# A change to a kernel

A Trainium2 kernel in Tile. Each change is traced through the code before it is run; then its result is given, and at the end why.

## The reference

~~~python
import jax, jax.numpy as jnp
from jax import lax
import numpy as np
D_MODEL = 1024
BATCH = 1
SEQ = 1024
DEPTH = 1
HGRN_WIDTH = D_MODEL
HGRN_HEADS = 8
HGRN_EXPAND = HGRN_WIDTH // HGRN_HEADS
HGRN_HEAD_V = HGRN_WIDTH // HGRN_HEADS
HGRN_FDIM = HGRN_HEADS * HGRN_EXPAND
GLA_HEADS = 4
GLA_KEY = D_MODEL // 2
GLA_VAL = D_MODEL
GLA_HEAD_K = GLA_KEY // GLA_HEADS
GLA_HEAD_V = GLA_VAL // GLA_HEADS
GLA_GATE_RANK = 16
GLA_GATE_TAU = 16.0
N_BRANCH = 2
CHUNK = 64
EPS = 1e-6
F_FLOOR = 1e-20
IN_SPLITS = (HGRN_FDIM, HGRN_FDIM, HGRN_WIDTH, HGRN_WIDTH,
             GLA_KEY, GLA_KEY, GLA_VAL, GLA_VAL,
             GLA_GATE_RANK,
             N_BRANCH * D_MODEL)
D_IN = sum(IN_SPLITS)
IN_OFFSETS = tuple(int(v) for v in np.cumsum(IN_SPLITS)[:-1])
kernel_name = "hybrid_hgrn2_gla_adaln"
def rms_norm(x, w):
    xf = x.astype(jnp.float32)
    y = xf * lax.rsqrt(jnp.mean(xf * xf, axis=-1, keepdims=True) + EPS)
    return (y * w.astype(jnp.float32)).astype(x.dtype)
def chunked_gated_linear_attention(q, k, v, log_a, scale):
    B, T, H, K = q.shape
    V = v.shape[-1]
    n = T // CHUNK
    f32 = jnp.float32
    def to_chunks(t):
        return t.astype(f32).reshape(B, n, CHUNK, H, t.shape[-1]).transpose(1, 0, 3, 2, 4)
    qc, kc, vc, gc = to_chunks(q * scale), to_chunks(k), to_chunks(v), to_chunks(log_a)
    causal = jnp.tril(jnp.ones((CHUNK, CHUNK), dtype=bool))[:, :, None]
    def step(S, inp):
        qi, ki, vi, gi = inp
        b = jnp.cumsum(gi, axis=2)
        o_inter = jnp.einsum('bhck,bhkv->bhcv', qi * jnp.exp(b), S)
        diff = b[:, :, :, None, :] - b[:, :, None, :, :]
        decay = jnp.where(causal, jnp.exp(jnp.minimum(diff, 0.0)), 0.0)
        scores = jnp.einsum('bhtk,bhsk,bhtsk->bhts', qi, ki, decay)
        o_intra = jnp.einsum('bhts,bhsv->bhtv', scores, vi)
        b_last = b[:, :, -1:, :]
        S_new = S * jnp.exp(b_last[:, :, 0, :])[..., None] + jnp.einsum(
            'bhsk,bhsv->bhkv', ki * jnp.exp(b_last - b), vi)
        return S_new, o_inter + o_intra
    S0 = jnp.zeros((B, H, K, V), f32)
    _, o = lax.scan(step, S0, (qc, kc, vc, gc))
    return o.transpose(1, 0, 3, 2, 4).reshape(B, T, H, V).astype(v.dtype)
def hgrn2_branch(hq, hf, hi, hz, lb, norm_w):
    B, T, _ = hq.shape
    q = jax.nn.silu(hq).reshape(B, T, HGRN_HEADS, HGRN_EXPAND)
    fr = hf.astype(jnp.float32).reshape(B, T, HGRN_HEADS, HGRN_EXPAND)
    lb = jnp.clip(lb.astype(jnp.float32), 0.0, 1.0).reshape(HGRN_HEADS, HGRN_EXPAND)
    f = lb + (1.0 - lb) * jax.nn.sigmoid(fr)
    log_f = jnp.log(jnp.maximum(f, F_FLOOR))
    k = (1.0 - lb) * jax.nn.sigmoid(-fr)
    v = hi.reshape(B, T, HGRN_HEADS, HGRN_HEAD_V)
    o = chunked_gated_linear_attention(q, k, v, log_f, 1.0)
    o = rms_norm(o.reshape(B, T, HGRN_WIDTH), norm_w)
    return o * jax.nn.silu(hz)
def gla_branch(gq, gk, gv, gz, ga, alpha_w, alpha_b, norm_w):
    B, T, _ = gq.shape
    q = gq.reshape(B, T, GLA_HEADS, GLA_HEAD_K)
    k = gk.reshape(B, T, GLA_HEADS, GLA_HEAD_K)
    v = gv.reshape(B, T, GLA_HEADS, GLA_HEAD_V)
    log_a = jax.nn.log_sigmoid((ga @ alpha_w + alpha_b).astype(jnp.float32)) / GLA_GATE_TAU
    log_a = log_a.reshape(B, T, GLA_HEADS, GLA_HEAD_K)
    o = chunked_gated_linear_attention(q, k, v, log_a, GLA_HEAD_K ** -0.5)
    o = rms_norm(o, norm_w)
    return o.reshape(B, T, GLA_VAL) * jax.nn.silu(gz)
def setup_inputs(seed: int = 0) -> dict:
    key = jax.random.key(seed)
    ks = jax.random.split(key, 16)
    f32 = jnp.float32
    nrm = lambda k, shape, s: jax.random.normal(k, shape, f32) * s
    return {
        "x": nrm(ks[0], (BATCH, SEQ, D_MODEL), 1.0),
        "c": nrm(ks[1], (BATCH, D_MODEL), 1.0),
        "ada_w": nrm(ks[2], (DEPTH, D_MODEL, 3 * D_MODEL), 0.5 * D_MODEL ** -0.5),
        "ada_b": nrm(ks[3], (DEPTH, 3 * D_MODEL), 0.01),
        "norm_w": 1.0 + nrm(ks[4], (DEPTH, D_MODEL), 0.02),
        "w_in": nrm(ks[5], (DEPTH, D_MODEL, D_IN), D_MODEL ** -0.5),
        "hgrn_lb_logits": nrm(ks[6], (DEPTH, HGRN_FDIM), 0.5),
        "hgrn_norm_w": 1.0 + nrm(ks[7], (DEPTH, HGRN_WIDTH), 0.02),
        "gla_alpha_w": nrm(ks[8], (DEPTH, GLA_GATE_RANK, GLA_KEY), GLA_GATE_RANK ** -0.5),
        "gla_alpha_b": nrm(ks[9], (DEPTH, GLA_KEY), 0.1),
        "gla_norm_w": 1.0 + nrm(ks[10], (DEPTH, GLA_HEAD_V), 0.02),
        "w_branch": nrm(ks[11], (DEPTH, N_BRANCH, HGRN_WIDTH, D_MODEL), HGRN_WIDTH ** -0.5),
        "w_out": nrm(ks[12], (DEPTH, D_MODEL, D_MODEL), D_MODEL ** -0.5),
        "final_norm_w": 1.0 + nrm(ks[13], (D_MODEL,), 0.02),
    }
def reference(x, c, ada_w, ada_b, norm_w, w_in, hgrn_lb_logits, hgrn_norm_w, gla_alpha_w,
              gla_alpha_b, gla_norm_w, w_branch, w_out, final_norm_w):
    B, T, _ = x.shape
    c_act = jax.nn.silu(c)
    p = jax.nn.softmax(hgrn_lb_logits.astype(jnp.float32), axis=0)
    lb_all = jnp.cumsum(p, axis=0) - p[0:1]
    for l in range(DEPTH):
        mod = c_act @ ada_w[l] + ada_b[l]
        shift, scale, gate = jnp.split(mod, 3, axis=-1)
        h = rms_norm(x, norm_w[l]) * (1.0 + scale[:, None, :]) + shift[:, None, :]
        proj = h @ w_in[l]
        hq, hf, hi, hz, gq, gk, gv, gz, ga, mg = jnp.split(proj, IN_OFFSETS, axis=-1)
        y_h = hgrn2_branch(hq, hf, hi, hz, lb_all[l], hgrn_norm_w[l])
        y_g = gla_branch(gq, gk, gv, gz, ga, gla_alpha_w[l], gla_alpha_b[l], gla_norm_w[l])
        u_h = y_h @ w_branch[l, 0]
        u_g = y_g @ w_branch[l, 1]
        mg = jax.nn.sigmoid(mg.reshape(B, T, N_BRANCH, D_MODEL))
        merged = mg[:, :, 0] * u_h + mg[:, :, 1] * u_g
        x = x + gate[:, None, :] * (merged @ w_out[l])
    return rms_norm(x, final_norm_w)
_drawn_inputs = setup_inputs
def setup_inputs(seed=0):
    import zlib
    import numpy as np
    out = dict(_drawn_inputs(seed))
    spreads = {}
    factors = {'ada_b': 8.0,
     'norm_w': 8.0,
     'hgrn_norm_w': 8.0,
     'gla_alpha_b': 8.0,
     'gla_norm_w': 8.0,
     'final_norm_w': 2.741}
    for name, (base, spread) in spreads.items():
        noise = np.random.default_rng([zlib.crc32(name.encode()), seed]).standard_normal(out[name].shape)
        drawn = base * np.exp(spread * noise) if base else spread * noise
        out[name] = __import__('jax').numpy.asarray(drawn.astype(out[name].dtype))
    for name, factor in factors.items():
        out[name] = (out[name] * factor).astype(out[name].dtype)
    return out
~~~

## The kernel

This version passes the check below. Parts that the changes do not touch are left out, as marked.

~~~python
from collections import deque
from contextlib import ExitStack
import concourse.bass as bass
import concourse.tile as tile
from concourse import mybir
from concourse.masks import make_identity
from concourse._compat import with_exitstack
F32 = mybir.dt.float32
F32R = mybir.dt.float32r
I32 = mybir.dt.int32
AF = mybir.ActivationFunctionType
ALU = mybir.AluOpType
P = 128
D = 1024
T = 1024
KT = D // P
NCH = T // P
EPS = 1e-6
F_FLOOR = 1e-20
TAU = 16.0
C_HQ, C_HF, C_HI, C_HZ = 0, 1024, 2048, 3072
C_GQ, C_GK, C_GV, C_GZ, C_GA, C_MG = 4096, 4608, 5120, 6144, 7168, 7184
N_SLOTS = 46
class Slots:
    def __init__(self, pool, n):
        self.pool = pool
        self.free_list = deque(range(n))
        self.owner = {}
        self.serial = 0
        self.low = n
    def get(self, shape, dtype=F32):
        if not self.free_list:
            self.dump()
        i = self.free_list.popleft()
        self.low = min(self.low, len(self.free_list))
        self.serial += 1
        t = self.pool.tile([P] + list(shape), dtype, tag=f"s{i}", name=f"b{self.serial}")
        import sys; self.owner[id(t)] = (i, t, f'{sys._getframe(1).f_code.co_name}:{sys._getframe(1).f_lineno}')
        return t
# ... lines 40 to 42 left out
    def free(self, *tiles):
        for t in tiles:
            i, _, _ = self.owner.pop(id(t))
            self.free_list.append(i)
@with_exitstack
def hybrid_trunk_kernel(
    ctx: ExitStack,
    tc: tile.TileContext,
    x, c, ada_w, ada_b, norm_w, w_in, lb_logits, hgrn_norm_w,
    alpha_w, alpha_b, gla_norm_w, w_branch, w_out, final_norm_w,
    out,
):
    nc = tc.nc
    x2, o2 = x[0], out[0]
    w_in2 = w_in[0]
    cp = ctx.enter_context(tc.tile_pool(name="const", bufs=1))
    sp = ctx.enter_context(tc.tile_pool(name="slots", bufs=1))
    dp = ctx.enter_context(tc.tile_pool(name="dram", bufs=1, space=bass.MemoryType.DRAM))
    ps_d = ctx.enter_context(tc.tile_pool(name="ps_d", bufs=2, space=bass.MemoryType.PSUM))
    ps_s = ctx.enter_context(tc.tile_pool(name="ps_s", bufs=1, space=bass.MemoryType.PSUM))
    ps_m = ctx.enter_context(tc.tile_pool(name="ps_m", bufs=2, space=bass.MemoryType.PSUM))
    S = Slots(sp, N_SLOTS)
    cnt = [0]
    def dtile():
        cnt[0] += 1
        return ps_d.tile([P, T], F32, tag="d", name=f"pd{cnt[0]}")
    def mtile():
        cnt[0] += 1
        return ps_m.tile([P, 512], F32, tag="m", name=f"pm{cnt[0]}")
    sc_ps = ps_s.tile([P, T], F32, name="sc_ps")
    ident = cp.tile([P, P], F32, name="ident")
    make_identity(nc, ident)
    ones = cp.tile([P, P], F32, name="ones")
    nc.gpsimd.memset(ones, 1.0)
# ... lines 77 to 106 stand in the diff
    ssx = cp.tile([P, NCH], F32, name="ssx")
    rsx = cp.tile([P, NCH], F32, name="rsx")
    modv = cp.tile([P, 2, KT], F32, name="modv")
    amul = cp.tile([P, KT], F32, name="amul")
    def split(src, hi=None, lo=None):
        if hi is None:
            hi = S.get(list(src.shape[1:]), F32R)
            lo = S.get(list(src.shape[1:]), F32R)
        nc.scalar.copy(hi, src)
# ... lines 116 to 142 stand in the diff
        nc.scalar.activation(b, b, AF.Identity, bias=modv[:, 0, d:d + 1], scale=amul[:, d:d + 1])
        split(b, h_hi[d][:, sl], h_lo[d][:, sl])
    def load_mod(d0, nd):
        kq = 4 // nd
        parts = []
        for kk in range(KT // kq):
            b = S.get([kq, 2, nd * P])
            for half in range(2):
                c0 = half * D + d0 * P
                nc.sync.dma_start(b[:, :, half, :], ada_w[0, kk * kq * P:(kk + 1) * kq * P, c0:c0 + nd * P].rearrange(
                    "(k p) f -> p k f", p=P))
            parts.append(b)
# ... lines 155 to 161 stand in the diff
                nc.vector.tensor_scalar_mul(acc, src, cs[:, k:k + 1])
            else:
                nc.vector.scalar_tensor_tensor(acc, src, cs[:, k:k + 1], acc, ALU.mult, ALU.add)
        pm = mtile()
        for half in range(2):
            for i in range(nd):
                o = pm[:, half * nd + i:half * nd + i + 1]
                for k in range(on_pe):
# ... lines 170 to 176 stand in the diff
                                       vec[:, R_NW + d0:R_NW + d0 + nd], ALU.add, ALU.mult)
    NG = 6
    wa_hi = [S.get([2, 512], F32R) for _ in range(4)]
# ... lines 180 to 182 left out
    def wg(part, k, f):
        wa, wb = ((wa_hi, wb_hi), (wa_lo, wb_lo))[part]
        if f < 4:
# ... lines 186 to 198 stand in the diff
    def qk_out(f, half, ps):
        dst = qk_t[f][:, half * 512:half * 512 + 512]
        if f < 4:
            nc.scalar.activation(dst, ps, AF.Copy, scale=P ** -0.5)
        else:
            nc.vector.tensor_copy(dst, ps)
    def make_ga(half):
        pg = mtile()
        nc.vector.memset(pg, 0.0)
        for r in range(2):
            for j in range(4):
                d = r * 4 + j
                nc.tensor.matmul(pg[32 * j:32 * j + 16, :], wga[:, d, :], hT[half, d // 2][:, d % 2, :],
                                 start=(r == 0), stop=(r == 1))
        nc.scalar.copy(ga4[:, half * 512:half * 512 + 512], pg)
        S.free(*[hT[half, i] for i in range(4)])
    blocks = [(0, 1), (1, 1), (2, 2), (4, 2), (6, 2)]
    mods, raws = {}, {}
    def loads(bi):
        d0, nd = blocks[bi]
        mods[bi] = load_mod(d0, nd)
        for k in range(d0, d0 + nd):
# ... lines 221 to 227 stand in the diff
    for bi, (d0, nd) in enumerate(blocks):
# ... lines 229 to 241 stand in the diff
                                     start=(d == 0 and n == 0), stop=(d == KT - 1 and n == 2))
    ga4, aw4 = S.get([T]), S.get([512])
    nc.gpsimd.memset(aw4, 0.0)
    for j in range(4):
        nc.gpsimd.dma_start(aw4[32 * j:32 * j + 16, :], alpha_w[0])
    make_ga(0)
# ... lines 248 to 257 stand in the diff
            if f % 2 == 0:
                pd = dtile()
            ps = pd[:, (f % 2) * 512:(f % 2) * 512 + 512]
            for d in range(KT):
# ... lines 262 to 268 stand in the diff
    oml = cp.tile([P, 8], F32, name="oml")
# ... lines 270 to 275 stand in the diff
        nc.scalar.activation(lb, lb, AF.Exp)
        nc.vector.tensor_copy(lsm, lb)
        nc.vector.reciprocal(lsm, lsm)
        nc.vector.tensor_mul(lb, lb, lsm)
        nc.vector.tensor_sub(lb, lb, lb)
        nc.vector.tensor_scalar(lb, lb, 0.0, 1.0, ALU.max, ALU.min)
        nc.vector.tensor_scalar(oml, lb, -1.0, 1.0, ALU.mult, ALU.add)
    eye32 = cp.tile([P, 32], F32, name="eye32")
    nc.gpsimd.tensor_add(eye32, ident[:, 0:32], ident[:, 32:64])
    nc.gpsimd.tensor_add(eye32, eye32, ident[:, 64:96])
    nc.gpsimd.tensor_add(eye32, eye32, ident[:, 96:128])
# ... lines 287 to 293 left out
    for n in (1, 4):
        m = cp.tile([P, 8 // n, 6, n], F32, name=f"mask{n}")
# ... lines 296 to 301 left out
    m = cp.tile([P, 1, 16], F32, name="mask16")
    nc.gpsimd.memset(m, 1.0)
    band(m[0:32], 16, 32, 1, 0)
# ... lines 305 to 314 stand in the diff
        raw = S.get([KT, P])
        nc.sync.dma_start(raw[:, :, 0:w], src.rearrange("(k p) f -> p k f", p=P))
        return raw, w
    def split_feat(lw):
        raw, w = lw
        hi = S.get([KT, P], F32R)
        lo = S.get([KT, P], F32R)
        split(raw[:, :, 0:w], hi[:, :, 0:w], lo[:, :, 0:w])
        S.free(raw)
        return hi, lo
    def mm_feat(wt, rhs, ps, w=P):
        hi, lo = wt
        r_hi, r_lo = rhs
        for k in range(KT):
            n = 0
            for a, b in ((hi, r_hi), (hi, r_lo), (lo, r_hi)):
                for th in range(2):
                    nc.tensor.matmul(ps[0:w, th * 512:(th + 1) * 512], a[:, k, 0:w],
                                     b[k][:, th * 512:(th + 1) * 512],
                                     start=(k == 0 and n == 0), stop=(k == KT - 1 and n == 2))
                n += 1
            yield
    class Feat:
        raws, parts = 1, 2
        def __init__(self, src, rhs, done, w=P):
            self.src, self.rhs, self.done, self.w = src, rhs, done, w
        def load(self):
            self.lw = load_feat(self.src, self.w)
        def prep(self):
            self.wt = split_feat(self.lw)
        def run(self):
            ps = dtile()
            yield from mm_feat(self.wt, self.rhs(), ps, self.w)
            S.free(*self.wt)
            self.done(ps)
    class Vblk:
        raws, parts = 2, 4
        def __init__(self, col, done):
            self.col, self.done = col, done
        def load(self):
            self.raw = []
            for kk in range(2):
                b = S.get([4, 256])
                nc.sync.dma_start(b, w_in2[kk * 512:(kk + 1) * 512, self.col:self.col + 256].rearrange(
                    "(k p) f -> p k f", p=P))
                self.raw.append(b)
        def prep(self):
            self.wt = []
            for b in self.raw:
                hi = S.get([4, 256], F32R)
                lo = S.get([4, 256], F32R)
                split(b, hi, lo)
                self.wt.append((hi, lo))
                S.free(b)
        def run(self):
            v = [S.get([4, 256]) for _ in range(2)]
            for g in range(2):
                ps = dtile()
                for i in range(4):
                    t = g * 4 + i
                    for k in range(KT):
                        hi, lo = self.wt[k // 4]
                        lh, ll = h_hi[k][:, t * P:(t + 1) * P], h_lo[k][:, t * P:(t + 1) * P]
                        o = ps[:, i * 256:(i + 1) * 256]
                        nc.tensor.matmul(o, lh, hi[:, k % 4, :], start=(k == 0), stop=False)
                        nc.tensor.matmul(o, lh, lo[:, k % 4, :], start=False, stop=False)
                        nc.tensor.matmul(o, ll, hi[:, k % 4, :], start=False, stop=(k == KT - 1))
                        if k % 4 == 3:
                            yield
                nc.scalar.copy(v[g].rearrange("p a b -> p (a b)"), ps)
            for hi, lo in self.wt:
                S.free(hi, lo)
            self.done(v)
    rhs_h = lambda: (h_hi, h_lo)
    def attention(q, k, f, v, vo, V, post):
        nvh = V // P
# ... lines 391 to 449 left out
        for c0 in range(0, 1):
            for g in range(2):
                pg = px[:, g:16:2]
# ... lines 453 to 463 left out
        for n in (16, 32, 64):
# ... lines 465 to 495 left out
            elif n == 32:
                for hf in range(2):
                    nc.scalar.copy(scT[64 * hf:64 * hf + 32, :, 64 * hf + 32:64 * hf + 64],
                                   sc_ps[64 * hf:64 * hf + 32, 0:256].rearrange("p (c t) -> p c t", c=NCH))
            else:
                nc.scalar.copy(scT[0:64, :, 64:128], sc_ps[0:64, 512:1024].rearrange("p (c t) -> p c t", c=NCH))
            yield 2.5 if n == 16 else 2
        kT = S.get([NCH, P])
        for g in range(2):
            nt = 4 if g == 0 else 3
            pt = mtile()
            for i in range(nt):
                ch = g * 4 + i
                nc.tensor.transpose(pt[:, i * P:(i + 1) * P], k[:, ch * P:(ch + 1) * P], ident)
            nc.scalar.copy(kT[:, g * 4:g * 4 + nt, :].rearrange("p c s -> p (c s)"), pt[:, 0:nt * P])
        S.free(k)
        yield 1.5
        per = 512 // V
        spp = 1024 // V
        st = [S.get([1024]) for _ in range((7 + spp - 1) // spp)]
        def state(ch):
            return st[(ch - 1) // spp][:, ((ch - 1) % spp) * V:((ch - 1) % spp + 1) * V]
# ... lines 518 to 520 left out
        while ch < NCH - 1:
            g = min(per, NCH - 1 - ch)
            pu = mtile()
            for i in range(g):
                nc.tensor.matmul(pu[:, i * V:(i + 1) * V], kT[:, ch + i, :], vch(ch + i), start=True, stop=True)
            for i in range(g):
# ... lines 527 to 529 left out
                else:
                    nc.vector.scalar_tensor_tensor(state(ch + i + 1), state(ch + i), cur[:, ch + i:ch + i + 1], u,
                                                   ALU.mult, ALU.add)
# ... lines 533 to 540 stand in the diff
                    o = po[:, i * P:(i + 1) * P]
                    nc.tensor.matmul(o, vch(ch)[:, vh * P:(vh + 1) * P], scT[:, ch, :], start=True, stop=(ch == 0))
                    if ch:
                        nc.tensor.matmul(o, state(ch)[:, vh * P:(vh + 1) * P], q[:, ch * P:(ch + 1) * P],
                                         start=False, stop=True)
                post(vh, half, po)
                yield 1.5
        S.free(q, *st)
    class Stream:
        def __init__(self):
            self.jobs = []
            self.loaded = self.prepped = 0
            self.side = deque()
        def ahead(self, i, loads, preps):
# ... lines 555 to 567 stand in the diff
        def go(self, loads=2, preps=1):
            for i, job in enumerate(self.jobs):
                self.ahead(i, loads, 0)
                for u, _ in enumerate(job.run()):
                    if u == 3:
                        self.ahead(i, loads, preps)
                    self.weave(1)
            self.jobs_done()
# ... lines 576 to 590 left out
    stream = Stream()
    J = stream.jobs
    y_g = [None] * 8
# ... lines 594 to 599 stand in the diff
                pz = mtile()
                nc.tensor.matmul(pz, aw4[:, h * P:(h + 1) * P], ga4[:, th * 512:(th + 1) * 512],
                                 start=True, stop=True)
                nc.scalar.activation(zb[:, th * 512:(th + 1) * 512], pz, AF.Identity,
                                     bias=vec[:, R_AB + h:R_AB + h + 1])
            nc.vector.tensor_scalar_min(m, zb, 0.0)
            nc.vector.scalar_tensor_tensor(zb, m, 2.0, zb, ALU.mult, ALU.subtract)
            nc.scalar.activation(zb, zb, AF.Exp)
            nc.scalar.activation(zb, zb, AF.Ln, bias=one_t)
            nc.vector.tensor_sub(m, m, zb)
# ... lines 610 to 617 stand in the diff
        def f(ps):
            s = S.get([T])
            nc.scalar.activation(s, ps, AF.Sigmoid)
# ... lines 621 to 623 left out
    def gla_attention(h):
        qk = g_state
        v = qk.pop(("v", h))
        g = {}
# ... lines 628 to 644 stand in the diff
            sl = slice(half * 512, half * 512 + 512)
            pn = mtile()
            nc.tensor.matmul(pn, ones, sq[0][:, sl], start=True, stop=True)
            nc.scalar.activation(rst[:, sl], pn, AF.Sqrt, bias=eps_t, scale=1.0 / 256)
        for half in range(4):
            sl = slice(half * 256, half * 256 + 256)
            nc.vector.reciprocal(rst[:, sl], rst[:, sl])
            for vh in range(2):
                nc.vector.tensor_mul(g[vh][:, sl], g[vh][:, sl], rst[:, sl])
            yield 1.5
        for vh in range(2):
            y_g[2 * h + vh] = g[vh]
        S.free(*sq.values())
    def gla_k_done(h):
        def f(ps):
            t = S.get([T])
# ... lines 661 to 665 left out
    def start_side(gen, wait=1):
        stream.side.append([gen, wait])
    class First:
        raws, parts = 0, 0
        def load(self):
            pass
        def prep(self):
            pass
        def run(self):
            pz = first_group()
            for i, _ in enumerate(pz):
                if i == 2:
                    make_ga(1)
                    start_side(alpha_side())
                yield
    J.append(First())
    for h in range(4):
# ... lines 683 to 689 left out
        J.append(Vblk(C_GV + h * 256, v_done))
    gate1 = {}
    t1 = [None] * 8
    def mg_done(store, d):
        def f(ps):
            s = S.get([T])
# ... lines 696 to 698 left out
    def split_y(src, hi, lo):
        for i in range(8):
            if hi[i] is None and src[i] is not None:
                hi[i], lo[i] = split(src[i])
                S.free(src[i])
                src[i] = None
    def rhs_yg():
        while stream.side:
            for _ in stream.side.popleft()[0]:
# ... lines 708 to 711 left out
    t1_dram = dp.tile([KT - KEEP, P, T], F32, name="t1_dram")
    def ug_done(d):
        def f(ps):
            s = gate1.pop(d)
            nc.vector.tensor_mul(s, s, ps)
            if d >= KEEP:
                nc.gpsimd.dma_start(t1_dram[d - KEEP], s)
                S.free(s)
            else:
                t1[d] = s
# ... lines 722 to 734 stand in the diff
    ssq = [None]
    def hq_done(h):
        return silu_done(h_state, ("q", h))
    def hf_done(h):
        def fn(ps):
            f, k = S.get([T]), S.get([T])
            nc.scalar.activation(f, ps, AF.Sigmoid)
            nc.scalar.activation(k, ps, AF.Sigmoid, scale=-1.0)
            nc.vector.tensor_scalar(f, f, oml[:, h:h + 1], lb[:, h:h + 1], ALU.mult, ALU.add)
# ... lines 744 to 748 left out
    def hgrn_attention(h):
        st = h_state
        v = st[("v", h // 2)]
        y = [None]
# ... lines 753 to 767 stand in the diff
        else:
            nc.gpsimd.tensor_add(ssq[0], ssq[0], sq[0])
            S.free(sq[0])
    for h in range(8):
# ... lines 772 to 777 stand in the diff
        def z_done(ps, h=h):
            silu_done(h_state, ("z", h))(ps)
            start_side(hgrn_attention(h))
        J.append(Feat(col(C_HZ + h * P), rhs_h, z_done))
    gate0 = {}
    m_hi, m_lo = [None] * 8, [None] * 8
    mg32 = [None] * 8
    rst_h = [None]
    def rhs_yh():
        while stream.side:
            for _ in stream.side.popleft()[0]:
                pass
        split_y(y_h, yh_hi, yh_lo)
        if rst_h[0] is None:
            rst_h[0] = S.get([T])
            for half in range(2):
                sl = slice(half * 512, half * 512 + 512)
                pn = mtile()
                nc.tensor.matmul(pn, ones, ssq[0][:, sl], start=True, stop=True)
                nc.scalar.activation(rst_h[0][:, sl], pn, AF.Sqrt, bias=eps_t, scale=1.0 / D)
            for i in range(4):
                sl = slice(i * 256, i * 256 + 256)
                nc.vector.reciprocal(rst_h[0][:, sl], rst_h[0][:, sl])
            S.free(ssq[0])
        return yh_hi, yh_lo
    mg0_left = [8]
    def mg0_done(d):
        def f(ps):
            mg_done(gate0, d)(ps)
            mg0_left[0] -= 1
            if mg0_left[0] == 0:
                S.free(*h_hi, *h_lo)
        return f
    def uh_done(d):
        def f(ps):
            s = gate0.pop(d)
            if d + 1 >= KEEP and d + 1 < KT:
                t1[d + 1] = S.get([T])
# ... lines 816 to 819 left out
            S.free(t1[d])
            mg32[d] = s
            if mg0_left[0] == 0:
                split_y(mg32, m_hi, m_lo)
# ... lines 824 to 895 stand in the diff
def kernel(**inputs):
    import numpy as _np
# ... lines 898 to 903 left out
    for name in _INS:
        a = _np.ascontiguousarray(inputs[name])
        arrays[f"in_{name}_dram"] = a
        args.append(nc.dram_tensor(f"in_{name}_dram", a.shape, _mybir.dt.from_np(a.dtype), kind="ExternalInput").ap())
    for i, (shape, dtype) in enumerate(_OUTS):
        dt = _mybir.dt.from_np(_np.dtype(dtype))
        args.append(nc.dram_tensor(f"out_{i}_dram", shape, dt, kind="ExternalOutput").ap())
# ... lines 911 to 915 left out
~~~

## The check

Each version is built for the chip and then run in the instruction-level simulator with its race detector on. The run must end, and the outputs must be finite and agree with the reference within bounds. A version can fail by a data race, a semaphore race, a deadlock, NaN or inf, wrong values, a read of memory that it has not written, or a refusal by the build. The simulator fills memory that was never written with NaN and refuses most reads of bytes that still belong to an earlier tile. Tile gives a tile its slot at its first write; tiles of one tag take their slots in the order in which the code first writes them, while other ready work may be reordered; a deadlock over slots is found when the kernel is built.

## Change 1, to the kernel above

~~~diff
--- before.py
+++ after.py
@@ -77,30 +77,39 @@
     eps_t = cp.tile([P, 1], F32, name="eps_t")
     nc.gpsimd.memset(eps_t, EPS)
     one_t = ones[:, 0:1]
-    rows = cp.tile([64, P], F32, name="rows")
-    R_SH, R_SC, R_NW, R_LB, R_HN, R_AB, R_GN, R_C = 0, 8, 16, 24, 32, 40, 44, 46
-    nrow = 54
-    def row_load(r0, src, n):
-        nc.gpsimd.dma_start(rows[r0:r0 + n, :], src.rearrange("(r p) -> r p", p=P))
-    row_load(R_C, c[0], 8)
-    row_load(R_SH, ada_b[0, 0:2 * D], 16)
-    row_load(R_NW, norm_w[0], 8)
-    row_load(R_LB, lb_logits[0], 8)
-    row_load(R_HN, hgrn_norm_w[0], 8)
-    row_load(R_AB, alpha_b[0], 4)
-    row_load(R_GN, gla_norm_w[0], 2)
+    R_C, R_SH, R_SC, R_NW = 0, 8, 16, 24
+    R_LB, R_HN, R_AB, R_GN = 32, 40, 48, 52
+    rows_a = cp.tile([32, P], F32, name="rows_a")
+    rows_b = cp.tile([22, P], F32, name="rows_b")
+    vec = cp.tile([P, 54], F32, name="vec")
+    def row_load(eng, dst, src):
+        eng.dma_start(dst, src.rearrange("(r p) -> r p", p=P))
+    row_load(nc.scalar, rows_a[0:8, :], c[0])
+    row_load(nc.scalar, rows_a[8:24, :], ada_b[0, 0:2 * D])
+    row_load(nc.scalar, rows_a[24:32, :], norm_w[0])
+    row_load(nc.gpsimd, rows_b[0:8, :], lb_logits[0])
+    row_load(nc.gpsimd, rows_b[8:16, :], hgrn_norm_w[0])
+    row_load(nc.gpsimd, rows_b[16:20, :], alpha_b[0])
+    row_load(nc.gpsimd, rows_b[20:22, :], gla_norm_w[0])
     def load_x(t):
         b = S.get([D])
         nc.sync.dma_start(b, x2[t * P:(t + 1) * P, :])
         return b
     x_t = [load_x(t) for t in range(4)]
     pv = mtile()
-    nc.tensor.transpose(pv[:, 0:nrow], rows[0:nrow, :], ident[0:nrow, 0:nrow])
-    vec = cp.tile([P, nrow], F32, name="vec")
-    nc.vector.tensor_copy(vec, pv[:, 0:nrow])
+    nc.tensor.transpose(pv[:, 0:32], rows_a, ident[0:32, 0:32])
+    nc.vector.tensor_copy(vec[:, 0:32], pv[:, 0:32])
     cs = cp.tile([P, KT], F32, name="cs")
     nc.scalar.activation(cs, vec[:, R_C:R_C + 8], AF.Sigmoid)
     nc.vector.tensor_mul(cs, cs, vec[:, R_C:R_C + 8])
+    warm = cp.tile([P, 1], F32, name="warm")
+    nc.scalar.activation(warm, cs[:, 0:1], AF.Square)
+    nc.scalar.activation(warm, warm, AF.Sqrt)
+    scT = cp.tile([P, NCH, P], F32, name="scT")
+    blk = cp.tile([P, NCH, 32], F32, name="blk")
+    xb = cp.tile([P, 32, 80], F32, name="xb")
+    scT_f = scT.rearrange("p c t -> p (c t)")
+    xb_f = xb.rearrange("p b c -> p (b c)")
     h_hi = [S.get([T], F32R) for _ in range(KT)]
     h_lo = [S.get([T], F32R) for _ in range(KT)]
     hT = {}
@@ -116,27 +125,37 @@
         nc.vector.tensor_sub(lo, src, hi.bitcast(F32))
         return hi, lo
     def norm_x(half, xs):
+        t0 = half * 4
         for i, xt in enumerate(xs):
-            t = half * 4 + i
+            acc = ssx[:, t0 + i:t0 + i + 1]
             junk = S.get([D])
-            nc.scalar.activation(junk, xt, AF.Square, accum_out=ssx[:, t:t + 1])
+            if i % 2:
+                nc.vector.scalar_tensor_tensor(junk, xt, 1.0, xt, ALU.mult, ALU.mult, accum_out=acc)
+            else:
+                nc.scalar.activation(junk, xt, AF.Square, accum_out=acc)
             S.free(junk)
-            nc.scalar.activation(rsx[:, t:t + 1], ssx[:, t:t + 1], AF.Sqrt, bias=eps_t, scale=1.0 / D)
-            nc.vector.reciprocal(rsx[:, t:t + 1], rsx[:, t:t + 1])
-            nc.vector.tensor_scalar_mul(xt, xt, rsx[:, t:t + 1])
-    def transpose_x(half, xs):
-        for d in range(KT):
-            if d % 2 == 0:
-                hT[half, d // 2] = S.get([2, 512])
-            pt = mtile() if half == 0 or d % 2 == 0 else mtile()
-            for i in range(4):
-                nc.tensor.transpose(pt[:, i * P:(i + 1) * P], xs[i][:, d * P:(d + 1) * P], ident)
-            dst = hT[half, d // 2][:, d % 2, :]
-            if d % 2:
-                nc.vector.tensor_copy(dst, pt)
+        rs = rsx[:, t0:t0 + 4]
+        nc.scalar.activation(rs, ssx[:, t0:t0 + 4], AF.Sqrt, bias=eps_t, scale=1.0 / D)
+        nc.vector.reciprocal(rs, rs)
+        for i, xt in enumerate(xs):
+            r = rsx[:, t0 + i:t0 + i + 1]
+            if i % 2:
+                nc.scalar.activation(xt, xt, AF.Copy, scale=r)
             else:
-                nc.scalar.copy(dst, pt)
-        S.free(*xs)
+                nc.vector.tensor_scalar_mul(xt, xt, r)
+    def transpose_x(half, xs, d):
+        if d % 2 == 0:
+            hT[half, d // 2] = S.get([2, 512])
+        pt = mtile()
+        for i in range(4):
+            nc.tensor.transpose(pt[:, i * P:(i + 1) * P], xs[i][:, d * P:(d + 1) * P], ident)
+        dst = hT[half, d // 2][:, d % 2, :]
+        if d % 2:
+            nc.vector.tensor_copy(dst, pt)
+        else:
+            nc.scalar.copy(dst, pt)
+        if d == KT - 1:
+            S.free(*xs)
     def make_h(half, d):
         b = hT[half, d // 2][:, d % 2, :]
         sl = slice(half * 512, half * 512 + 512)
@@ -155,7 +174,7 @@
         return parts
     def make_mod(d0, nd, parts, on_pe):
         kq = 4 // nd
-        acc = S.get([2, nd * P])
+        acc = scT_f[:, (d0 // 2 % 2) * 512:(d0 // 2 % 2) * 512 + 2 * nd * P].rearrange("p (a f) -> p a f", a=2)
         for k in range(on_pe, KT):
             src = parts[k // kq][:, k % kq]
             if k == on_pe:
@@ -170,7 +189,7 @@
                     nc.tensor.matmul(o, parts[k // kq][:, k % kq, half, i * P:(i + 1) * P], cs[:, k:k + 1],
                                      start=(k == 0), stop=False)
                 nc.tensor.matmul(o, acc[:, half, i * P:(i + 1) * P], one_t, start=(on_pe == 0), stop=True)
-        S.free(acc, *parts)
+        S.free(*parts)
         nc.vector.tensor_add(modv[:, :, d0:d0 + nd], pm[:, 0:2 * nd].rearrange("p (a b) -> p a b", a=2),
                              vec[:, R_SH:R_SH + 16].rearrange("p (a b) -> p a b", a=2)[:, :, d0:d0 + nd])
         nc.vector.scalar_tensor_tensor(amul[:, d0:d0 + nd], modv[:, 1, d0:d0 + nd], 1.0,
@@ -186,13 +205,12 @@
             return wa[k // 2][:, k % 2, f * P:(f + 1) * P]
         return wb[k // 4][:, k % 4, (f - 4) * P:(f - 3) * P]
     def load_wg(k):
-        raw = S.get([NG * P])
+        raw = xb_f[:, (k % 3) * 768:(k % 3) * 768 + 768]
         nc.sync.dma_start(raw, w_in[0, k * P:(k + 1) * P, C_GQ:C_GQ + NG * P])
         return raw
     def prep_wg(k, raw):
         split(raw[:, 0:512], wa_hi[k // 2][:, k % 2, :], wa_lo[k // 2][:, k % 2, :])
         split(raw[:, 512:768], wb_hi[k // 4][:, k % 4, :], wb_lo[k // 4][:, k % 4, :])
-        S.free(raw)
     g_state = {}
     wga = cp.tile([P, KT, 16], F32, name="wga")
     nc.gpsimd.dma_start(wga, w_in[0, :, C_GA:C_GA + 16].rearrange("(k p) f -> p k f", p=P))
@@ -221,7 +239,9 @@
             raws[k] = load_wg(k)
     loads(0)
     norm_x(0, x_t)
-    transpose_x(0, x_t)
+    make_mod(0, 1, mods.pop(0), 4)
+    transpose_x(0, x_t, 0)
+    transpose_x(0, x_t, 1)
     acc0 = [dtile(), dtile()]
     accs = [acc0[f // 2][:, (f % 2) * 512:(f % 2) * 512 + 512] for f in range(4)]
     accs += [sc_ps[:, 0:512], sc_ps[:, 512:1024]]
@@ -229,13 +249,16 @@
         if bi + 1 < len(blocks):
             loads(bi + 1)
         else:
-            x_t = [load_x(t) for t in range(4, 8)]
-        make_mod(d0, nd, mods.pop(bi), 4 if bi == 0 else 1)
+            x_t2 = [load_x(t) for t in range(4, 8)]
+        if bi:
+            make_mod(d0, nd, mods.pop(bi), 0)
         for d in range(d0, d0 + nd):
             make_h(0, d)
             prep_wg(d, raws.pop(d))
+            if d + 2 < KT:
+                transpose_x(0, x_t, d + 2)
             if d == KT - 1:
-                norm_x(1, x_t)
+                norm_x(1, x_t2)
             for f in range(NG):
                 for n, (a, b) in enumerate(((0, h_hi), (1, h_hi), (0, h_lo))):
                     nc.tensor.matmul(accs[f], wg(a, d, f), b[d][:, 0:512],
@@ -248,10 +271,9 @@
     qk_t = [S.get([T]) for _ in range(NG)]
     for f in range(NG):
         g_state[("q", f) if f < 4 else ("k", f - 4)] = qk_t[f]
-    transpose_x(1, x_t)
-    for f in range(NG):
         qk_out(f, 0, accs[f])
     for d in range(KT):
+        transpose_x(1, x_t2, d)
         make_h(1, d)
     def first_group():
         for f in range(NG):
@@ -262,7 +284,8 @@
                 for n, (a, b) in enumerate(((0, h_hi), (1, h_hi), (0, h_lo))):
                     nc.tensor.matmul(ps, wg(a, d, f), b[d][:, 512:1024],
                                      start=(d == 0 and n == 0), stop=(d == KT - 1 and n == 2))
-                yield
+                if d % 2:
+                    yield
             qk_out(f, 1, ps)
         S.free(*wa_hi, *wa_lo, *wb_hi, *wb_lo)
     lb = cp.tile([P, 8], F32, name="lb")
@@ -270,6 +293,9 @@
     lmx = cp.tile([P, 8], F32, name="lmx")
     lsm = cp.tile([P, 8], F32, name="lsm")
     def lower_bound():
+        pv = mtile()
+        tc.keep_in_program_order(nc.tensor.transpose(pv[:, 0:22], rows_b, ident[0:22, 0:22]))
+        nc.vector.tensor_copy(vec[:, 32:54], pv[:, 0:22])
         logit = vec[:, R_LB:R_LB + 8]
         nc.vector.tensor_copy(lmx, logit)
         nc.vector.tensor_sub(lb, logit, lmx)
@@ -305,10 +331,7 @@
     for qd in range(1, 4):
         nc.gpsimd.tensor_copy(m[32 * qd:32 * qd + 32], m[0:32])
     masks[16] = m.bitcast(I32)
-    scT = cp.tile([P, NCH, P], F32, name="scT")
     nc.gpsimd.memset(scT, 0.0)
-    blk = cp.tile([P, NCH, 32], F32, name="blk")
-    xb = cp.tile([P, 32, 80], F32, name="xb")
     tots = [cp.tile([P, 376], F32, name=f"tot{i}") for i in range(2)]
     head_no = [0]
     def load_feat(src, w=P):
@@ -533,8 +556,8 @@
             ch += g
             yield 1.5
         S.free(kT)
-        for half in range(2):
-            for vh in range(nvh):
+        for vh in range(nvh):
+            for half in range(2):
                 po = mtile()
                 for i in range(4):
                     ch = half * 4 + i
@@ -555,13 +578,13 @@
             room = lambda: len(S.free_list)
             while self.loaded < min(len(self.jobs), i + 1 + loads):
                 job = self.jobs[self.loaded]
-                if self.loaded > i and room() < job.raws + 1:
+                if self.loaded > i and room() < job.raws + 4:
                     break
                 job.load()
                 self.loaded += 1
             while self.prepped < min(self.loaded, i + 1 + preps):
                 job = self.jobs[self.prepped]
-                if self.prepped > i and room() < job.parts:
+                if self.prepped > i and room() < job.parts + 1:
                     break
                 job.prep()
                 self.prepped += 1
@@ -594,6 +617,7 @@
     yg_hi, yg_lo = [None] * 8, [None] * 8
     alphas = {}
     def alpha_side():
+        lower_bound()
         for h in range(4):
             zb, m = S.get([T]), S.get([T])
             for th in range(2):
@@ -610,8 +634,6 @@
             nc.scalar.activation(m, m, AF.Exp, scale=1.0 / TAU)
             S.free(zb)
             alphas[h] = m
-            if h == 0:
-                lower_bound()
             yield 4
         S.free(ga4, aw4)
     def silu_done(store, key):
@@ -628,17 +650,15 @@
         sq = {}
         def post(vh, half, po):
             if half == 0:
-                g[vh] = S.get([T])
+                g[vh] = qk.pop(("z", h, vh))
                 sq[vh] = S.get([T])
             sl = slice(half * 512, half * 512 + 512)
             nc.scalar.activation(sq[vh][:, sl], po, AF.Square)
             nc.vector.scalar_tensor_tensor(g[vh][:, sl], po, vec[:, R_GN + vh:R_GN + vh + 1],
-                                           qk[("z", h, vh)][:, sl], ALU.mult, ALU.mult)
+                                           g[vh][:, sl], ALU.mult, ALU.mult)
         yield from attention(qk.pop(("q", h)), qk.pop(("k", h)), alphas[h], v, 0, 256, post)
         S.free(*v)
         nc.gpsimd.tensor_add(sq[0], sq[0], sq[1])
-        for vh in range(2):
-            S.free(qk.pop(("z", h, vh)))
         yield 2.5
         rst = sq[1]
         for half in range(2):
@@ -722,13 +742,34 @@
             if d == 7:
                 S.free(*yg_hi, *yg_lo)
         return f
-    LOOK = 3
+    LOOK = 4
     for d in range(LOOK):
         J.append(Feat(col(C_MG + D + d * P), rhs_h, mg_done(gate1, d)))
     for d in range(8):
         J.append(Feat(w_branch[0, 1, :, d * P:(d + 1) * P], rhs_yg, ug_done(d)))
         if d + LOOK < 8:
             J.append(Feat(col(C_MG + D + (d + LOOK) * P), rhs_h, mg_done(gate1, d + LOOK)))
+    gate_b = [None]
+    def gate_side():
+        gacc, gbias = S.get([D]), S.get([D])
+        nc.sync.dma_start(gbias[0:1, :], ada_b[0:1, 2 * D:3 * D])
+        for k in range(KT):
+            b = S.get([D])
+            nc.sync.dma_start(b, ada_w[0, k * P:(k + 1) * P, 2 * D:3 * D])
+            if k == 0:
+                nc.vector.tensor_scalar_mul(gacc, b, cs[:, 0:1])
+            else:
+                nc.vector.scalar_tensor_tensor(gacc, b, cs[:, k:k + 1], gacc, ALU.mult, ALU.add)
+            S.free(b)
+            yield 1
+        gate_b[0] = S.get([D])
+        for half in range(2):
+            sl = slice(half * 512, half * 512 + 512)
+            pg = mtile()
+            nc.tensor.matmul(pg, ones, gacc[:, sl], start=True, stop=False)
+            nc.tensor.matmul(pg, ones[0:1, :], gbias[0:1, sl], start=False, stop=True)
+            nc.scalar.copy(gate_b[0][:, sl], pg)
+        S.free(gacc, gbias)
     h_state = {}
     y_h = [None] * 8
     yh_hi, yh_lo = [None] * 8, [None] * 8
@@ -753,15 +794,14 @@
         sq = [None]
         def post(vh, half, po):
             if half == 0:
-                y[0], sq[0] = S.get([T]), S.get([T])
+                y[0], sq[0] = st.pop(("z", h)), S.get([T])
             sl = slice(half * 512, half * 512 + 512)
             nc.scalar.activation(sq[0][:, sl], po, AF.Square)
             nc.vector.scalar_tensor_tensor(y[0][:, sl], po, vec[:, R_HN + h:R_HN + h + 1],
-                                           st[("z", h)][:, sl], ALU.mult, ALU.mult)
+                                           y[0][:, sl], ALU.mult, ALU.mult)
         yield from attention(st.pop(("q", h)), st.pop(("k", h)), st.pop(("f", h)), v, (h % 2) * P, P, post)
         if h % 2:
             S.free(*v)
-        S.free(st.pop(("z", h)))
         y_h[h] = y[0]
         if ssq[0] is None:
             ssq[0] = sq[0]
@@ -772,6 +812,8 @@
         if h % 2 == 0:
             def v_done2(v, h=h):
                 h_state[("v", h // 2)] = v
+                if h == 0:
+                    start_side(gate_side())
             J.append(Vblk(C_HI + h * P, v_done2))
         J.append(Feat(col(C_HQ + h * P), rhs_h, hq_done(h)))
         J.append(Feat(col(C_HF + h * P), rhs_h, hf_done(h)))
@@ -824,72 +866,72 @@
             if d == 7:
                 S.free(*yh_hi, *yh_lo, rst_h[0])
         return f
-    LOOK2 = 2
+    LOOK2 = 3
     for d in range(LOOK2):
         J.append(Feat(col(C_MG + d * P), rhs_h, mg0_done(d)))
     for d in range(8):
         J.append(Feat(w_branch[0, 0, :, d * P:(d + 1) * P], rhs_yh, uh_done(d)))
         if d + LOOK2 < 8:
             J.append(Feat(col(C_MG + (d + LOOK2) * P), rhs_h, mg0_done(d + LOOK2)))
-    stream.go()
-    gacc = S.get([D])
-    for k in range(KT):
-        b = S.get([D])
-        nc.sync.dma_start(b, ada_w[0, k * P:(k + 1) * P, 2 * D:3 * D])
-        if k == 0:
-            nc.vector.tensor_scalar_mul(gacc, b, cs[:, 0:1])
-        else:
-            nc.vector.scalar_tensor_tensor(gacc, b, cs[:, k:k + 1], gacc, ALU.mult, ALU.add)
-        S.free(b)
-    gbias = S.get([D])
-    nc.sync.dma_start(gbias[0:1, :], ada_b[0:1, 2 * D:3 * D])
-    fnw = S.get([D])
-    nc.sync.dma_start(fnw, final_norm_w.partition_broadcast(P))
-    gate_b = S.get([D])
-    for half in range(2):
-        sl = slice(half * 512, half * 512 + 512)
-        pg = mtile()
-        nc.tensor.matmul(pg, ones, gacc[:, sl], start=True, stop=False)
-        nc.tensor.matmul(pg, ones[0:1, :], gbias[0:1, sl], start=False, stop=True)
-        nc.scalar.copy(gate_b[:, sl], pg)
-    S.free(gacc, gbias)
-    xr = []
-    for t in range(NCH):
-        b = S.get([D])
-        nc.sync.dma_start(b, x2[t * P:(t + 1) * P, :])
-        xr.append(b)
     sso = cp.tile([P, NCH, 2], F32, name="sso")
     rso = cp.tile([P, NCH], F32, name="rso")
-    for half in range(2):
-        sl = slice(half * 512, half * 512 + 512)
-        wt = []
-        for kk in range(4):
-            raw = S.get([2, 512])
-            nc.sync.dma_start(raw, w_out[0, kk * 256:(kk + 1) * 256, sl].rearrange("(k p) f -> p k f", p=P))
-            hi, lo = split(raw)
-            S.free(raw)
-            wt.append((hi, lo))
-        for t in range(NCH):
-            po = dtile()[:, 0:512]
-            for k in range(KT):
-                hi, lo = wt[k // 2]
-                lh, ll = m_hi[k][:, t * P:(t + 1) * P], m_lo[k][:, t * P:(t + 1) * P]
-                nc.tensor.matmul(po, lh, hi[:, k % 2, :], start=(k == 0), stop=False)
-                nc.tensor.matmul(po, lh, lo[:, k % 2, :], start=False, stop=False)
-                nc.tensor.matmul(po, ll, hi[:, k % 2, :], start=False, stop=(k == KT - 1))
-            tmp = S.get([512])
-            nc.vector.tensor_mul(tmp, po, gate_b[:, sl])
-            nc.vector.tensor_add(xr[t][:, sl], xr[t][:, sl], tmp)
-            nc.scalar.activation(tmp, xr[t][:, sl], AF.Square, accum_out=sso[:, t, half:half + 1])
-            S.free(tmp)
-            if half == 1:
-                nc.vector.tensor_add(rso[:, t:t + 1], sso[:, t, 0:1], sso[:, t, 1:2])
-                nc.scalar.activation(rso[:, t:t + 1], rso[:, t:t + 1], AF.Sqrt, bias=eps_t, scale=1.0 / D)
-                nc.vector.reciprocal(rso[:, t:t + 1], rso[:, t:t + 1])
-                nc.vector.scalar_tensor_tensor(xr[t], xr[t], rso[:, t:t + 1], fnw, ALU.mult, ALU.mult)
-                nc.sync.dma_start(o2[t * P:(t + 1) * P, :], xr[t])
-        for hi, lo in wt:
-            S.free(hi, lo)
+    xr = [None] * NCH
+    fnw = [None]
+    class OutBlk:
+        raws, parts = 4, 8
+        def __init__(self, half):
+            self.half, self.sl = half, slice(half * 512, half * 512 + 512)
+        def load(self):
+            self.raw = []
+            for kk in range(4):
+                b = S.get([2, 512])
+                nc.sync.dma_start(b, w_out[0, kk * 256:(kk + 1) * 256, self.sl].rearrange("(k p) f -> p k f", p=P))
+                self.raw.append(b)
+        def prep(self):
+            self.wt = []
+            for b in self.raw:
+                self.wt.append(split(b))
+                S.free(b)
+        def run(self):
+            half, sl = self.half, self.sl
+            if half == 0:
+                fnw[0] = S.get([D])
+                nc.sync.dma_start(fnw[0], final_norm_w.partition_broadcast(P))
+                xr[0] = load_x(0)
+            for t in range(NCH):
+                if half == 0 and t + 1 < NCH:
+                    xr[t + 1] = load_x(t + 1)
+                po = dtile()[:, 0:512]
+                for k in range(KT):
+                    hi, lo = self.wt[k // 2]
+                    lh, ll = m_hi[k][:, t * P:(t + 1) * P], m_lo[k][:, t * P:(t + 1) * P]
+                    nc.tensor.matmul(po, lh, hi[:, k % 2, :], start=(k == 0), stop=False)
+                    nc.tensor.matmul(po, lh, lo[:, k % 2, :], start=False, stop=False)
+                    nc.tensor.matmul(po, ll, hi[:, k % 2, :], start=False, stop=(k == KT - 1))
+                r = xr[t][:, sl]
+                tmp = blk.rearrange("p c t -> p (c t)") if False else xb_f[:, (t % 2) * 512:(t % 2) * 512 + 512]
+                nc.vector.tensor_mul(tmp, po, gate_b[0][:, sl])
+                nc.vector.tensor_add(r, r, tmp)
+                junk = xb_f[:, 1024 + (t % 2) * 512:1024 + (t % 2) * 512 + 512]
+                nc.scalar.activation(junk, r, AF.Square, accum_out=sso[:, t, half:half + 1])
+                f = fnw[0]
+                if half == 0:
+                    nc.vector.tensor_mul(r, r, f[:, sl])
+                else:
+                    rs = rso[:, t:t + 1]
+                    nc.vector.tensor_add(rs, sso[:, t, 0:1], sso[:, t, 1:2])
+                    nc.scalar.activation(rs, rs, AF.Sqrt, bias=eps_t, scale=1.0 / D)
+                    nc.vector.reciprocal(rs, rs)
+                    nc.scalar.activation(xr[t][:, 0:512], xr[t][:, 0:512], AF.Copy, scale=rs)
+                    nc.sync.dma_start(o2[t * P:(t + 1) * P, 0:512], xr[t][:, 0:512])
+                    nc.vector.scalar_tensor_tensor(r, r, rs, f[:, sl], ALU.mult, ALU.mult)
+                    nc.sync.dma_start(o2[t * P:(t + 1) * P, 512:1024], r)
+                yield
+            for hi, lo in self.wt:
+                S.free(hi, lo)
+    J.append(OutBlk(0))
+    J.append(OutBlk(1))
+    stream.go()
 _INS = ['x', 'c', 'ada_w', 'ada_b', 'norm_w', 'w_in', 'hgrn_lb_logits', 'hgrn_norm_w',
         'gla_alpha_w', 'gla_alpha_b', 'gla_norm_w', 'w_branch', 'w_out', 'final_norm_w']
 _OUTS = [((1, 1024, 1024), 'float32')]
~~~

### Trace

1. Hunks in order.
- H1: `rows` becomes `rows_a`/`rows_b`; new `R_*` offsets; `vec[:, 32:54]` filled later; `warm`; `scT`, `blk`, `xb` declared early with flat views.
- H2: `norm_x` batched over DVE and ACT; `transpose_x` takes one `d`.
- H3, H4: `acc` lives in `scT_f`.
- H5: `raw` lives in `xb_f`, three windows of 768.
- H6, H7: `make_mod(0,1,..,4)` hoisted; later `on_pe` 0; transposes run two ahead; `x_t2`.
- H8, H9: half-1 transposes interleaved; fewer yields.
- H10: `lower_bound` transposes `rows_b` through tag "m".
- H11: declarations removed, `memset(scT)` stays.
- H12: `vh` loop outside `half`.
- H13: larger slot margins.
- H14, H15: `lower_bound()` first in `alpha_side`.
- H16, H18: `post` works in place on the z tile.
- H17, H19: `LOOK` 4; `gate_side`, started at h == 0.
- H20: `LOOK2` 3; `OutBlk` jobs.

2. H1 offsets. `rows_a`: c 0:8, ada_b 8:24, norm_w 24:32, so R_C 0, R_SH 8, R_SC 16, R_NW 24. `rows_b` lands at 32: lb 32, hn 40, ab 48, gn 52:54. All agree. The three ACT-queue DMAs are fp32 to fp32, without cast. `warm` is written by Square before Sqrt reads it, and its input is non-negative.

3. Is `vec[:, 32:54]` read early? Readers are `R_LB` (inside `lower_bound`, after the copy), `R_AB` (after `lower_bound()` in `alpha_side`), `R_GN` and `R_HN` in `post`. `gla_attention` uses `alphas[h]`, which exists only after `alpha_side` has run past `lower_bound()`. The transpose's result is passed to `tc.keep_in_program_order`; the Trainium skill does not say what that call does, and it carries no data.

4. H2. For odd i, `scalar_tensor_tensor(junk, xt, 1.0, xt, mult, mult, accum_out=acc)` gives x·x with both inputs at partition 0. The accumulating operation is not named in the call. The Trainium skill, "VectorE: DVE Perf Modes", states that an op may also write out its accumulator, but not which reduction this form uses; the printed lines do not settle it. `ssx[:, t0:t0+4]` has four writers before the Sqrt. `AF.Copy` with `scale=r` takes a `[128,1]` SBUF pointer on ACT, no bias; the Trainium skill, "ScalarE activation tables: per-element evaluation and per-set limits", allows pointer scale but notes that Copy gets special operand handling in the back end. This stays an open refusal risk.

5. H6/H7 transposes. d = 0, 1 are done before the loop; trip d issues d+2: d=0 gives 2, d=3 gives 5, d=5 gives 7, which frees `x_t`. `make_h(0,d)` always finds `hT[0, d//2]` written. `x_t2` is loaded at bi=4, after that free, and normalised at d=7. PSUM: "d" 2×2 banks, `sc_ps` 2, "m" 2×1, total 8, unchanged. Each `mtile` is evacuated right after its writes, so two slots rotate without a cycle.

6. H3 `acc` windows. d0 = 0,1,2,4,6 gives offsets 0,0,512,0,512 and widths 256,256,512,512,512, inside 1024. `k == on_pe` writes first, so nothing unwritten is read. With `on_pe` 0 the PE loop is empty and the `acc` matmul has `start=True, stop=True` on each column; several starts in one bank are harmless since none accumulates later. Reuse is a write after read in one tile, tracked by Tile. `memset(scT, 0.0)` is traced later, before `stream.go()`, so attention sees zeros.

7. H5: does a load overwrite a window before `prep_wg` reads it? Lines 218 to 221: `loads` runs `raws[k] = load_wg(k)` for k in d0..d0+nd. Trace order:
- `loads(0)`: k=0 to window 0.
- bi=0: `loads(1)`, k=1 to window 1; prep 0.
- bi=1: `loads(2)`, k=2 to window 2, k=3 to window 0 (prep 0 done); prep 1.
- bi=2: `loads(3)` comes first: k=4 to window 1 (prep 1 done), k=5 to window 5%3 = 2. `prep_wg(2, ...)` is traced afterwards and reads window 2.
- bi=3: `loads(4)`: k=6 to window 0 (prep 3 done), k=7 to window 1, before `prep_wg(4, ...)` reads window 1.

Four blocks are live (2,3,4,5, then 4,5,6,7) in three windows. `xb` is one tile, so Tile orders write 2, write 5, read in trace order. `prep_wg(2)` splits rows 640:768 of `w_in` instead of 256:384, and `prep_wg(4)` rows 896:1024 instead of 512:640. The access is ordered and the bytes are written and finite. Two of eight k-blocks of all GLA q columns and the first two k heads are wrong, which alters the GLA branch on every schedule.

8. H9. `first_group` now yields 4 per f, 24 in all; `i == 2` still occurs, after all `make_h(1,d)` are traced. `make_ga(1)` finds its four `hT` tiles.

9. H12 with H16. Order is now (0,0),(0,1),(1,0),(1,1); `half == 0` comes first for each vh, so `g[vh]` and `sq[vh]` exist. Output and second input are the same slice, exact overlap, each half multiplied once. The removed frees match the transfer of ownership to `y_g`. H18 has nvh = 1 and pops z once.

10. H13, LOOK, LOOK2. More gate tiles are held, while in-place z saves slots. Lines 40 to 42 and 576 to 590 are left out, so the slot count cannot be formed; running out would stop the build.

11. `gate_side`. k=0 writes `gacc` first; `gbias[0:1]` is the only row read. It is queued at h=0 and `rhs_yh` drains `stream.side` before `OutBlk.run`, so `gate_b[0]` is set.

12. `OutBlk`. `m_hi` is complete once `uh_done(7)` runs with `mg0_left` 0. `tmp` 0:1024 and `junk` 1024:2048 fit in 2560 and follow the last attention. Half 0 squares `r` before multiplying by `fnw`; half 1 scales columns 0:512 by `rs`, and 512:1024 by `rs` and `fnw`. Both halves equal x·rstd·w. `xr[t]` is loaded one trip ahead: t=6 loads 7, t=7 loads none.

13. Weighing. Refusal through steps 3, 4 or 10 is possible and would come earlier, but no printed line shows it. The overwrite in step 7 is certain, raises no race or unwritten read, and corrupts the q and k projections with finite numbers. The forecast is wrong values.

Verdict before the run: it gives wrong values (chance of passing: 3 in 100).

### Result

The version gave wrong values.

~~~text
output 0 (1, 1024, 1024): relative error 5.966e-01 (under 2e-2 is asked for); farthest at (0, 137, 821): -3.6045784950256348 for 17.83983039855957
~~~

## Trying a fix

Step 7 found this fault: windows `k % 3` of `xb_f` make k=5 replace 2 and k=7 replace 4 before `prep_wg`. Finite but wrong q and k weights account for `relative error 5.966e-01`. Each refill must follow its window's split.

~~~diff
--- before.py
+++ after.py
@@ -236,7 +236,7 @@
         d0, nd = blocks[bi]
         mods[bi] = load_mod(d0, nd)
-        for k in range(d0, d0 + nd):
-            raws[k] = load_wg(k)
     loads(0)
+    for k in range(3):
+        raws[k] = load_wg(k)
     norm_x(0, x_t)
     make_mod(0, 1, mods.pop(0), 4)
@@ -256,4 +256,6 @@
             make_h(0, d)
             prep_wg(d, raws.pop(d))
+            if d + 3 < KT:
+                raws[d + 3] = load_wg(d + 3)
             if d + 2 < KT:
                 transpose_x(0, x_t, d + 2)
~~~

Blocks 0, 1 and 2 fill three different windows; block d+3 then enters window d % 3 only after block d has been split, so every `prep_wg` reads its own rows. Eight loads remain, and no slot or SBUF space is added. A load now waits on earlier splits on the sync queue, but no cycle follows. The unnamed accumulation in `norm_x` is the main risk of a hidden second fault. Chance of passing: 85 in 100.

The patched version passed the check.

The pass confirms the window order as the fault, in the simulator; the patched version was not run on a chip. The patch cures it: block d+3 goes into window d % 3 right after the split of block d, which is order the three windows need anyway. It gives up only loading blocks 5 and 7 ahead of the splits of 2 and 4. The two hunks were run together, so neither is proven alone.

## Why change 1 failed

A window of `xb_f` keeps its block only until the next load into it is traced. Tile keeps a write and a read of the same bytes in program order, so it guards whatever order the code gives and cannot tell that the block is the wrong one. Before the change, `raw = S.get([NG * P])` gave each live block a slot of its own until `S.free(raw)`. A chip would multiply the same wrong rows (not run).

The trace in hindsight. Step 7 decided the case; its windows, row ranges and affected heads recount correctly. The build accepted `tc.keep_in_program_order`, `AF.Copy` with `scale=r` and the slot demand, so the refusal doubts of steps 3, 4 and 10 fall. The patched version keeps the DVE `scalar_tensor_tensor(..., accum_out=acc)` for odd tiles and its values agree with the reference within the bound, which bears out a sum for step 4's open question in the simulator. The check finds no second fault behind the first. Step 10 stopped at left-out lines without guessing.

To carry over. When a change moves a prefetched buffer from an allocated slot into windows of one tile indexed by `k % n`, list in trace order each load and each read per window, and check that no load is traced before the read of the block it replaces. Tile orders such an overwrite without complaint, so it shows only as wrong values.
